# A change to a kernel

A Trainium2 kernel in Tile. Each change is traced through the code before it is run; then its result is given, and at the end why.

## The inputs

From the reference program:

~~~python
D_MODEL = 1024
BATCH = 1
SEQ = 512
DEPTH = 1
D_RNN = 1280
RNN_BLOCKS = 10
RNN_BW = D_RNN // RNN_BLOCKS
CONV_W = 4
LRU_C = 8.0
N_HEADS = 8
HEAD_DIM = 128
D_ATT = N_HEADS * HEAD_DIM
KV_RANK = 256
IDX_HEADS = 8
IDX_DIM = 64
TOPK_MAX = 256
Q_BLOCK = 128
IDX_SCALE = IDX_DIM ** -0.5 * IDX_HEADS ** -0.5
ATT_SCALE = HEAD_DIM ** -0.5
N_GROUPS = 4
EXP_PER_GROUP = 8
N_EXPERTS = N_GROUPS * EXP_PER_GROUP
TOP_K_INNER = 2
D_EXPERT = 512
MOE_BLOCK = 128
N_BRANCH = 2
EPS = 1e-6
SPLITS = (D_RNN, D_RNN, D_ATT, KV_RANK, IDX_HEADS * IDX_DIM, IDX_DIM, IDX_HEADS, N_BRANCH * D_MODEL)
D_IN = sum(SPLITS)
DEPTH_2 = 2
GRID_W = 64
NA_HEADS = 8
NA_HEAD_DIM = 64
NA_WIDTH = NA_HEADS * NA_HEAD_DIM
NA_WIN_ROWS = 8
NA_WIN_COLS = 16
NA_COL_BLOCK = NA_WIN_COLS
NA_KEY_COL_BLOCK = 2 * NA_WIN_COLS
DIFF_HEADS = 4
DIFF_HEAD_DIM = 64
DIFF_QK_WIDTH = DIFF_HEADS * 2 * DIFF_HEAD_DIM
DIFF_V_WIDTH = DIFF_HEADS * 2 * DIFF_HEAD_DIM
MLA_HEADS = 8
MLA_NOPE_DIM = 64
MLA_V_DIM = 64
def setup_inputs(seed=0):
    out = dict(first_inputs(seed))
    for name, value in second_inputs(seed + 1).items():
        if name != "x":
            out[name + "_2"] = value
    return out
def setup_inputs(seed=0):
    import zlib
    import numpy as np
    out = dict(_drawn_inputs(seed))
    spreads = {}
    factors = {'b_mod': 3.206,
     'norm1_g': 5.235,
     'conv_b': 6.79,
     'b_rg_a': 8.0,
     'b_rg_x': 8.0,
     'kv_norm_g': 8.0,
     'norm2_g': 7.306,
     'b_group': 7.373,
     'b_expert': 8.0,
     'final_g': 5.48,
     'b_gate_2': 8.0,
     'na_rpb_2': 8.0,
     'diff_lambda_2': 6.224,
     'diff_subln_g_2': 8.0,
     'mla_q_norm_g_2': 8.0,
     'mla_kv_norm_g_2': 8.0,
     'w_mla_qb_2': 5.013,
     'w_mla_kvb_2': 2.988}
    for name, (base, spread) in spreads.items():
        noise = np.random.default_rng([zlib.crc32(name.encode()), seed]).standard_normal(out[name].shape)
        drawn = base * np.exp(spread * noise) if base else spread * noise
        out[name] = __import__('jax').numpy.asarray(drawn.astype(out[name].dtype))
    for name, factor in factors.items():
        out[name] = (out[name] * factor).astype(out[name].dtype)
    return out
~~~

## The kernel

This version passes the check below. Parts that the changes do not touch are left out, as marked.

~~~python
import math
from contextlib import ExitStack
import numpy as np
import concourse.bass as bass
import concourse.tile as tile
from concourse import mybir
from concourse.bass import ds
F32 = mybir.dt.float32
F32R = mybir.dt.float32r
BF16 = mybir.dt.bfloat16
I32 = mybir.dt.int32
AF = mybir.ActivationFunctionType
OP = mybir.AluOpType
AX = mybir.AxisListType.X
PSUM = bass.MemoryType.PSUM
DRAM = bass.MemoryType.DRAM
T = 512
D = 1024
NEG = -1e30
ALPHA = 4.0 ** 0.25
D_FF = 2816
SHIFT = 20.0
# ... lines 23 to 53 left out
def build(ctx, tc, I, out, dbg=None):
    nc = tc.nc
    V, S, G, PE = nc.vector, nc.scalar, nc.gpsimd, nc.tensor
    cp = ctx.enter_context(tc.tile_pool(name="cp", bufs=1))
    sb = ctx.enter_context(tc.tile_pool(name="sb", bufs=1))
    pp = ctx.enter_context(tc.tile_pool(name="pp", bufs=1, space=PSUM))
    dr = ctx.enter_context(tc.tile_pool(name="dr", bufs=1, space=DRAM))
    load = nc.sync.dma_start
    NB = dict(PG=24, PT=6, SG=5, SA=7, LO=4, RAW=3, WH=3, WL=3, SM=24)
    uid = [0]
    def t_(shape, dt, tag, name):
        uid[0] += 1
        return sb.tile(shape, dt, tag=tag, bufs=NB[tag], name=f"{name}_{uid[0]}")
    def pg(name, dt=F32R, shape=(128, 2, 512)):
        return t_(list(shape), dt, "PG", name)
    def pt_(name, dt=F32R, shape=(128, 2, 512)):
        return t_(list(shape), dt, "PT", name)
    def weave(*streams):
        live = [[g, n, 0] for g, n in streams]
        while live:
            s = min(live, key=lambda e: e[2] / e[1])
            s[2] += 1
            try:
                next(s[0])
            except StopIteration:
                live.remove(s)
# ... lines 80 to 94 left out
    def sg(name, w=512, dt=F32):
        return t_([128, w], dt, "SG", name)
    def sa(name, w=512, dt=F32):
        return t_([128, w], dt, "SA", name)
    def sm(name, w, dt=F32):
        return t_([128, w], dt, "SM", name)
    def mmp(name, tag="mm"):
        uid[0] += 1
        return pp.tile([128, 512], F32, tag=tag, bufs=dict(mm=4, tr=3, po=1)[tag], name=f"{name}_{uid[0]}")
    def trp(name):
        return mmp(name, "tr")
    def const(name, shape, dt=F32):
        return cp.tile(list(shape), dt, name=name)
    def f(ap):
        return ap.bitcast(F32)
    def split(hi, lo, src, eng=None):
        S.copy(hi, src)
        (eng or V).tensor_tensor(lo, src, f(hi), OP.subtract)
    def split_sb(hi, lo, src):
        V.tensor_copy(hi, src)
        V.tensor_tensor(lo, src, f(hi), OP.subtract)
# ... lines 116 to 147 left out
    def rsqrt(v, n):
        y = sm("rsy", n)
        S.activation(y, v, AF.Abs_reciprocal_sqrt)
        t = sm("rst", n)
        V.tensor_tensor(t, y, y, OP.mult)
        V.scalar_tensor_tensor(t, t, -0.5, v, OP.mult, OP.mult)
        V.scalar_tensor_tensor(t, t, 1.5, y, OP.add, OP.mult)
        return t
# ... lines 156 to 170 left out
    def bn_part(src, st=None, j=0, k=1):
        if st is None:
            st = sm("bst", 6 * k)
        V.bn_stats(st[:, 6 * j:6 * j + 6], src)
        return st
    def bn_done(st):
        mv = sm("bmv", 2)
        V.bn_aggr(mv, st.rearrange("p (a b) -> p a b", b=6))
        return mv
    def bn(src, n):
        k = -(-n // 512)
        st = None
        for j in range(k):
            st = bn_part(src[:, j * 512:min(n, j * 512 + 512)], st, j, k)
        return bn_done(st)
    def rms_stat(src, n, eps):
        return rms_of(bn(src, n), eps)
    def rms_of(mv, eps):
        v = sm("msq", 1)
        V.scalar_tensor_tensor(v, mv[:, 0:1], mv[:, 0:1], mv[:, 1:2], OP.mult, OP.add)
        V.tensor_scalar(v, v, eps, None, OP.add)
        return rsqrt(v, 1)
    def ln_stat(mv, v):
        r = rsqrt(v, 1)
        nm = sm("bnm", 1)
        V.scalar_tensor_tensor(nm, mv[:, 0:1], -1.0, r, OP.mult, OP.mult)
        return r, nm
    def transposed(tiles, name, evac):
        w = tiles[0].shape[1]
        for k in range(w // 128):
            b = trp(f"{name}{k}")
            for i in range(4):
                PE.transpose(b[:, i * 128:(i + 1) * 128], tiles[i][:, k * 128:(k + 1) * 128], ident)
            evac(k, b)
    def affine_pages(tiles, gcol, bcol, name):
        pages = []
        def ev(k, b):
            s = sg("aff")
            if bcol is None:
                S.activation(s, b, AF.Copy, scale=gcol[:, k:k + 1])
            else:
                S.activation(s, b, AF.Identity, bias=bcol[:, k:k + 1], scale=gcol[:, k:k + 1])
            p = pg(name)
            split_sb(p[:, 0], p[:, 1], s)
            pages.append(p)
        transposed(tiles, name, ev)
        return pages
    def groups(kt, g):
        n = -(-kt // g)
        base, r = divmod(kt, n)
        o, k = [], 0
        for i in range(n):
            w = base + (1 if i < r else 0)
            o.append((k, w))
            k += w
        return o
    def mm3(ps, l, r, start, stop):
        mmk(ps, [(l, r)], start, stop)
    def mmk(ps, pairs, start, stop):
        for n, (l, r) in enumerate(pairs):
            PE.matmul(ps, l[0], r[1], start=start and n == 0, stop=False)
            PE.matmul(ps, l[1], r[0], start=False, stop=False)
        for n, (l, r) in enumerate(pairs):
            PE.matmul(ps, l[0], r[0], start=False, stop=stop and n == len(pairs) - 1)
    def stacked_k(src, name, view=lambda t: t):
        p = pg(name)
        for m in range(2):
            own, other = slice(64 * m, 64 * m + 64), slice(64 - 64 * m, 128 - 64 * m)
            S.copy(view(p[own, m]), src[own])
            V.tensor_tensor(view(p[other, m]), src[own], f(view(p[own, m])), OP.subtract)
        return p
    def stacked_q(src, name):
        p = pg(name)
        lo = t_([128, 2, 512], F32R, "LO", name)
        for m in range(2):
            own, other = slice(64 * m, 64 * m + 64), slice(64 - 64 * m, 128 - 64 * m)
            S.copy(p[own, m], src[own])
            V.tensor_tensor(lo[own, m], src[own], f(p[own, m]), OP.subtract)
            G.tensor_copy(lo[other, m], f(lo[own, m]))
            G.tensor_copy(p[other, m], f(p[own, m]))
        return p, lo
    def mm_stacked(ps, q, k, m, cols):
        PE.matmul(ps, q[1][:, m, cols], k, start=True, stop=False)
        PE.matmul(ps, q[0][:, m, cols], k, start=False, stop=True)
    class FM:
        def __init__(self, W, xs, base, end, eng=None):
            self.eng = eng
            self.W, self.xs, self.base, self.end = W, xs, base, end
            self.kgs = groups(len(xs), 8)
            self.cur = -1
        def fetch(self, c0):
            gi = (c0 - self.base) // 256
            if gi != self.cur:
# ... lines 264 to 268 left out
                for k0, g in self.kgs:
                    r = t_([128, g, gw], F32, "RAW", "raw")
                    load(r, self.W[k0 * 128:(k0 + g) * 128, g0:g0 + gw].rearrange("(k p) n -> p k n", p=128))
                    self.raws.append(r)
            return c0 - self.g0
        def early(self, cols, name="fm"):
            o = []
            for fm, c0 in cols:
                o0 = fm.fetch(c0)
                hi = t_([128, 8, 128], F32R, "WH", "wh")
                lo = t_([128, 8, 128], F32R, "WL", "wl")
                split(hi, lo, fm.raws[0][:, :, o0:o0 + 128], fm.eng)
                o.append((mmp(name), hi, lo))
            for tk in (slice(0, 256), slice(256, 512)):
                for ps, hi, lo in o:
                    mmk(ps[:, tk], [((hi[:, k], lo[:, k]), (x[:, 0, tk], x[:, 1, tk])) for k, x in enumerate(self.xs)], True, True)
            return [ps for ps, _, _ in o]
        def tile(self, c0, w=128, name="fm"):
            o = self.fetch(c0)
            ps = mmp(name)
            kt = len(self.xs)
            for (k0, g), raw in zip(self.kgs, self.raws):
                hi = t_([128, g, w], F32R, "WH", "wh")
                lo = t_([128, g, w], F32R, "WL", "wl")
                split(hi, lo, raw[:, :, o:o + w], self.eng)
                xs = self.xs[k0:k0 + g]
                mmk(ps[0:w, :], [((hi[:, k], lo[:, k]), (x[:, 0], x[:, 1])) for k, x in enumerate(xs)],
                    k0 == 0, k0 + g == kt)
            return ps
    class TM:
        def __init__(self, kt, W, c0, n, name="tm", lead=0, tail=0):
            self.kt, self.W, self.c0, self.n, self.name, self.lead, self.tail = kt, W, c0, n, name, lead, tail
            gr = 2048 // n
            raws = [(k, min(gr, kt - k)) for k in range(0, kt, gr)] if n == 512 else groups(kt, gr)
            self.pieces = [(k0, k1, g1) for k0, g in raws for k1, g1 in groups(g, 1024 // n)]
            self.size = dict(raws)
            self.raw = {}
            for p in self.pieces[:lead]:
                self.fetch(p[0])
            self.first = None
        def fetch(self, k0):
            n, g = self.n, self.size[k0]
            if k0 not in self.raw:
                self.raw[k0] = t_([128, g, n], F32, "RAW", "raw")
                load(self.raw[k0], self.W[k0 * 128:(k0 + g) * 128, self.c0:self.c0 + n].rearrange("(k p) n -> p k n", p=128))
            return self.raw[k0]
        def piece(self, p, page=None):
            k0, k1, g1 = p
            raw = self.fetch(k0)
            if page is not None:
                hi, lo = page("wh"), page("wl")
            else:
                hi = t_([128, g1, self.n], F32R, "WH", "wh")
                lo = t_([128, g1, self.n], F32R, "WL", "wl")
            split(hi, lo, raw[:, k1:k1 + g1, :])
            return k0 + k1, g1, hi, lo
        def prepare(self):
            if self.first is None:
                self.first = [self.piece(p) for p in self.pieces[:self.lead]]
            return self
        def run(self, xs, evac, nxt=None):
            n, kt = self.n, self.kt
            pss = [None] * 4
            def products(i, k, g, hi, lo):
                if pss[i] is None:
                    pss[i] = mmp(f"{self.name}{i}")
                tk = slice(i * 128, (i + 1) * 128)
                mmk(pss[i][:, 0:n], [((xs[k + m][:, 0, tk], xs[k + m][:, 1, tk]), (hi[:, m], lo[:, m])) for m in range(g)],
                    k == 0, k + g == kt)
            end = len(self.pieces) - self.tail
            self.prepare()
            if self.lead:
                for i in range(4):
# ... lines 342 to 357 left out
    def dense_tm_g(xs, W, c0, n, evac, name="tm", **k):
        yield from TM(len(xs), W, c0, n, name, **k).run(xs, evac)
    def lagging(gen, later, lag=1):
        for _ in gen:
            while len(later) > lag:
                later.pop(0)()
        while later:
            later.pop(0)()
    def dense_tm(*a, **k):
        for _ in dense_tm_g(*a, **k):
            pass
# ... lines 369 to 391 left out
    PLAN = [(1, 1, 1, 1), (0, 0, 0, 0), (1, 1, 0, 0), (1, 1, 1, 1)]
    def mod_weights(j):
        raws = []
        k0 = 0
        while k0 < 8:
            big = PLAN[j][k0 // 2]
            g = 4 if big else 2
            raw = t_([128, g, 2, 256], F32, "RAW" if big else "PT", "raw")
            for t in range(2):
                load(raw[:, :, t], w_mod[k0 * 128:(k0 + g) * 128, t * 1024 + j * 256:t * 1024 + (j + 1) * 256]
# ... lines 402 to 405 left out
    def index_weights(j):
        raw = pg("qiw", F32)
        load(raw, w_in[j * 256:(j + 1) * 256, 3840:4352].rearrange("(k p) n -> p k n", p=128))
        return raw
    def modulation(j, raws):
        acc = sa("macc")
        a2 = acc.rearrange("p (t n) -> p t n", t=2)
        for k in range(8):
            src = raws[k]
            if k == 0:
                V.tensor_scalar(a2, src, csil[:, 0:1], None, OP.mult)
            else:
                V.scalar_tensor_tensor(a2, src, csil[:, k:k + 1], a2, OP.mult, OP.add)
        return acc
    def modulated_input(j, acc):
        ps = trp("modc")
        for m in range(4):
            PE.matmul(ps[:, m:m + 1], acc[:, m * 128:(m + 1) * 128], ones[:, 0:1], start=True, stop=True)
        c2 = slice(2 * j, 2 * j + 2)
        V.tensor_tensor(modc[:, c2], ps[:, 0:2], col["b_mod"][:, c2], OP.add)
# ... lines 426 to 437 left out
    def index_queries(j, raw):
        hi = t_([128, 2, 512], F32R, "WH", "wh")
        lo = t_([128, 2, 512], F32R, "WL", "wl")
        split(hi, lo, raw, G)
        for m in range(4):
            cs = slice(m * 128, m * 128 + 128)
            mmk(qps[m], [((hi[:, t, cs], lo[:, t, cs]), (uT[2 * j + t][:, 0], uT[2 * j + t][:, 1])) for t in range(2)],
                j == 0, j == 3)
# ... lines 446 to 461 left out
    def ev_ckv(i, ps):
        r = rms_stat(ps, 256, 1e-6)
        c = sg("chat", 256)
        S.activation(c, ps, AF.Copy, scale=r)
        chat.append(c)
# ... lines 467 to 469 left out
    ps = fm.tile(4352, 72)
# ... lines 471 to 504 left out
    def top_k(r0, r1):
        for r in range(r0, r1):
            for i in range(1, 4):
                m8 = sm("m8", 8)
                V.max(m8, sel[i])
                V.match_replace(sel[i], m8, sel[i], -3e38)
                yield
        if r1 == 16:
            for i in range(1, 4):
                V.tensor_scalar(sel[i], sel[i], -1e38, NEG, OP.is_gt, OP.mult)
# ... lines 515 to 541 left out
    gate_d = dr.tile([16, 128, 512], F32, name="gate_d")
    gT = []
    def gate(d):
        pga = fma.tile(4424 + 128 * d)
        th = sg("ga")
        S.activation(th, pga, AF.Sigmoid)
        load(gate_d[d], th)
    def rg_first(b, keep):
# ... lines 550 to 555 left out
        ps = fmx.tile(128 * b)
# ... lines 557 to 564 left out
    def rg_gates(b, w2, xc, y, keep):
        wh, wl = w2[:, 0], w2[:, 1]
        pr = trp("rga")
        mm3(pr, (wh[:, 0], wl[:, 0]), (xc[:, 0], xc[:, 1]), True, True)
        pi = trp("rgx")
        mm3(pi, (wh[:, 1], wl[:, 1]), (xc[:, 0], xc[:, 1]), True, True)
        tx = pt_("tx", F32)
        t, gx = tx[:, 0], tx[:, 1]
        S.activation(t, pr, AF.Sigmoid, bias=col["b_rg_a"][:, b:b + 1])
        S.activation(gx, pi, AF.Sigmoid, bias=col["b_rg_x"][:, b:b + 1])
        G.tensor_tensor(gx, gx, y, OP.mult)
        keep.append((b, t, gx))
# ... lines 577 to 595 left out
    def rg_last(b, a, u, gx, y):
# ... lines 597 to 602 left out
        ps = fmg.tile(1280 + 128 * b)
# ... lines 604 to 612 left out
    def rg_lru():
        prev = []
        for g in range(6):
            keep = []
            for n in range(2):
                if g < 5:
# ... lines 619 to 621 left out
                    yield
                if prev:
                    rg_last(*prev[n])
                    yield
                if g < 5:
                    gates()
            if g < 5:
                prev = rg_decay(keep)
                yield
    def chain(*gs):
        for g in gs:
            yield from g
    weave((rg_lru(), 36), (chain(index_scores(), top_k(0, 8)), 50))
    A_d = dr.tile([8, 128, 512], F32, name="A_d")
    fmy = FM(I["w_rnn_out"][0], gT, 0, 1024)
    def branch_a():
        for d in range(8):
            th = sg("ga")
            load(th, gate_d[d])
            pya = fmy.tile(128 * d)
            V.tensor_tensor(th, th, pya, OP.mult)
            load(A_d[d], th)
            yield
    mod_d = dr.tile([4, 1024], F32, name="mod_d")
    def mod_rows(m0, m1):
        for m in range(m0, m1):
# ... lines 648 to 658 left out
            for hf in range(2):
# ... lines 660 to 662 left out
                ps = trp("mrow")
                PE.matmul(ps[0:1, :], ones[:, 0:1], a[:, cs], start=True, stop=True)
                V.tensor_tensor(br[0:1, :], br[0:1, :], ps[0:1, :], OP.add)
                if m == 2:
# ... lines 667 to 679 left out
    P_d = dr.tile([16 * 960], F32, name="P_d")
# ... lines 681 to 685 left out
    E_d = dr.tile([8, 16 * 512 + 64], F32, name="E_d")
# ... lines 687 to 692 left out
    Bd = dr.tile([16, 128, 512], F32, name="Bd")
# ... lines 694 to 698 left out
    for l in range(2):
        lv = sg("lv", 256)
        load(lv, I["diff_lambda_2"][l].rearrange("a b -> (a b)").partition_broadcast(128))
        lp = sg("lp", 128)
        lv4 = lv.rearrange("p (a t b) -> p a t b", a=2, t=2)
# ... lines 704 to 716 left out
    def queries(h):
        ps = fmq.tile(2560 + 128 * h)
        p = pg("qT")
        split(p[:, 0], p[:, 1], ps)
        qT[h] = p
    def gate_b():
        for d in range(10, 16):
            gate(d)
            yield
    att = []
    kv = {}
    def latent_kv(g):
        raw = t_([128, 2, 2, 256], F32, "RAW", "raw")
        for n, nm in enumerate(("w_uk", "w_uv")):
            load(raw[:, n], I[nm][0].rearrange("(k p) h d -> p k (h d)", p=128)[:, :, g * 256:g * 256 + 256])
# ... lines 732 to 735 left out
        for hh in range(2):
            ps = mmp("ak")
            ks = slice(hh * 128, (hh + 1) * 128)
            mmk(ps, [((hi[:, 0, k, ks], lo[:, 0, k, ks]), (cT[k][:, 0], cT[k][:, 1])) for k in range(2)], True, True)
            p = pg("kP")
            split(p[:, 0], p[:, 1], ps)
            kps.append(p)
        for u in range(2):
            ps = mmp("av")
            for m in range(2):
                tk = slice((2 * u + m) * 128, (2 * u + m + 1) * 128)
                mmk(ps[:, m * 256:(m + 1) * 256], [((cT[k][:, 0, tk], cT[k][:, 1, tk]), (hi[:, 1, k], lo[:, 1, k]))
                                                   for k in range(2)], True, True)
            p = pg("vP")
            split(p[:, 0], p[:, 1], ps)
# ... lines 751 to 753 left out
    def att_score(h, i):
# ... lines 755 to 763 left out
        ps = trp("as")
        tk = slice(i * 128, (i + 1) * 128)
        mm3(ps[:, 0:n], (q[:, 0, tk], q[:, 1, tk]), (kP[:, 0, 0:n], kP[:, 1, 0:n]), True, True)
        if i % 2 == 0:
            Pr["bm"] = t_([128, 2, 512], F32, "LO", "bm")
# ... lines 769 to 779 left out
    def att_out(h, j):
        n = 512 - 128 * j
        b = trp("apt")
        for i in range(j, 4):
            PE.transpose(b[:, (i - j) * 128:(i - j + 1) * 128], Pr[h, i][:, j * 128:(j + 1) * 128], ident)
        pt = pt_("pt")
        split(pt[:, 0, 0:n], pt[:, 1, 0:n], b[:, 0:n])
        return lambda: att_products(h, j, pt)
    def att_products(h, j, pt):
        if j == 0:
            Pr["po"] = mmp("ao", "po")
        po, vP = Pr["po"], kv[h // 2][1]
        n = 512 - 128 * j
        hd = slice((h % 2) * 128, (h % 2) * 128 + 128)
        mm3(po[:, j * 128:512], (vP[j][:, 0, hd], vP[j][:, 1, hd]), (pt[:, 0, 0:n], pt[:, 1, 0:n]), j == 0, j == 3)
        if j == 3:
            p = pg("att")
            split(p[:, 0], p[:, 1], po)
            att.append(p)
    weave((pipelined(8, att_score, att_out), 36), (gate_b(), 6), (mod_rows(1, 4), 13))
    fmb = FM(I["w_att_out"][0], att, 0, 1024)
    mT = []
    for d in range(8):
        ps = fmb.tile(128 * d)
        a = sg("A")
        load(a, A_d[d])
        v = sg("mv")
        load(v, gate_d[8 + d])
        V.tensor_tensor(v, v, ps, OP.mult)
        G.tensor_tensor(v, v, a, OP.add)
        p = pg("mT")
        hi, lo = (p[:, n].rearrange("p (c r) -> p r c", r=8) for n in range(2))
        split(hi, lo, v.rearrange("p (r c) -> p r c", r=8))
        mT.append(p)
    def row(name, src):
        t = pg(name, F32, (128, 1024))
        load(t, src.partition_broadcast(128))
        return t
    g1R = row("g1R", mod_d[0])
    carved = [None, 1024]
    def carve(name, shape, dt=F32):
        n = int(np.prod(shape[1:]))
        if carved[1] + n > 1024:
            carved[0], carved[1] = carve_pages.pop(0), 0
        a = carved[0][:, carved[1]:carved[1] + n]
        carved[1] += n
        if len(shape) == 3:
            a = a.rearrange("p (a b) -> p a b", b=shape[2])
        elif len(shape) == 4:
            a = a.rearrange("p (a b c) -> p a b c", b=shape[2], c=shape[3])
        return a if dt == F32 else a.bitcast(dt)
    carve_pages = [pg("carve", F32, (128, 1024))]
    for p in carve_pages:
        G.memset(p[:, 0:1], 0.0)
    h1, h1t = [], []
    xv = I["x"][0].rearrange("(r c) d -> c r d", r=8)
    for i in range(4):
        x = t_([128, 2, 512], F32, "LO", "h1")
        h1t.append(x.rearrange("p t n -> p (t n)"))
        x = [x[:, hf] for hf in range(2)]
        for hf in range(2):
# ... lines 841 to 851 left out
    V.memset(oneb, 1.0)
    sh2R = row("sh2R", mod_d[1])
    sc2R = row("sc2R", mod_d[2])
    u2_d = dr.tile([512, 1024], F32, name="u2_d")
    wge = t_([128, 8, 36], F32, "SG", "wge")
# ... lines 857 to 869 left out
        def ev(i, ps):
            t = sg("mixt")
            V.tensor_tensor(t, ps, g1R[:, cs], OP.mult)
            V.tensor_tensor(h1[i][hf], h1[i][hf], t, OP.add)
            sts[i] = bn_part(h1[i][hf], sts.get(i), hf, 2)
            if hf == 0:
                hss[i] = pt_("u2", F32, (128, 1024))
            G.tensor_tensor(hss[i][:, cs], h1[i][hf], sc2R[:, cs], OP.mult)
            if hf:
                modulated(i)
        return ev
    def modulated(i):
        r = rms_of(bn_done(sts[i]), 1e-6)
        u = hss[i]
        for hf in range(2):
            cs = slice(hf * 512, hf * 512 + 512)
            V.scalar_tensor_tensor(u[:, cs], u[:, cs], r, sh2R[:, cs], OP.mult, OP.add)
        later.append(lambda: logits(i, u))
    def logits(i, u):
# ... lines 889 to 891 left out
        for q in range(2):
# ... lines 893 to 897 left out
            for k in range(4):
                cs = slice(k * 128, k * 128 + 128)
                ks.append(((wgh[:, 4 * q + k], wgl[:, 4 * q + k]), (p[:, 0, cs], p[:, 1, cs])))
        mmk(lg[0:36, i * 128:(i + 1) * 128], ks, True, True)
    for hf in range(2):
        lagging(dense_tm_g(mT, I["w_out"][0], hf * 512, 512, ev_mix(hf), "mix", tail=3 * hf), later, 2)
# ... lines 904 to 912 left out
    def bc(ap, n):
        return ap.unsqueeze(2).to_broadcast([128, 4, n])
    def br(ap, n):
        return ap.unsqueeze(1).to_broadcast([128, 4, n])
    def first_max(vals, n, name, oh):
        mx = carve(name + "m", [128, 4])
        V.tensor_reduce(mx, vals, AX, OP.max)
        V.tensor_tensor(oh, vals, bc(mx, n), OP.is_equal)
        V.tensor_tensor(oh, oh, br(rio[:, 0:n], n), OP.mult)
        ix = carve(name + "i", [128, 4])
        V.tensor_reduce(ix, oh, AX, OP.max)
        V.tensor_tensor(oh, oh, bc(ix, n), OP.is_equal)
        return mx
# ... lines 926 to 957 left out
    CAP = 64
    slot_tiles = [(const(f"tok{n}", [128, w], I32), const(f"ids{n}", [128, w], I32), const(f"gts{n}", [128, w]))
                  for n, w in enumerate((16, 32))]
    def halves(dst, src, paired):
        if not paired:
            return [(dst, src)]
        s2 = src.rearrange("p (j t) -> p t j", t=2)
        return [(dst[0:CAP], s2[0:CAP, 0]), (dst[CAP:128], s2[CAP:128, 1])]
    def slots(tiles, base, paired):
        tok, ids, gt = tiles
# ... lines 968 to 971 left out
        R = pt_("R", F32R, (128, 8, 128))
        n = CAP if paired else 128
        for o in range(0, 128, n):
            V.tensor_tensor(R[:, :, o:o + n], iota[:, 0:n].unsqueeze(1).to_broadcast([128, 8, n]),
# ... lines 976 to 986 left out
        def gates():
            ps = trp("slotg")
            for m in range(8):
                PE.matmul(ps[:, 0:64], R[:, m], payg[:, m // 2, m % 2], start=m == 0, stop=m == 7)
            a = sg("sg", 64)
            V.tensor_copy(a, ps[:, 0:64])
            V.tensor_tensor(a[:, 0:32], a[:, 0:32], a[:, 32:64], OP.add)
            for d, s in halves(gt, a[:, 0:32], paired):
                V.tensor_copy(d, s)
        return tok, ids, gt, gates
    tok0, ids0, gt0, gates0 = slots(slot_tiles[0], 0, True)
    ge = carve("ge", [128, 4, 4])
    V.tensor_tensor(ge, gl, bc(gm, 4), OP.subtract)
    S.activation(ge, ge, AF.Sigmoid, bias=shiftc)
    gw = carve("gw", [128, 4])
    V.tensor_reduce(gw, ge, AX, OP.add)
    gt = carve("gt", [128, 4, 4])
    V.tensor_tensor(gt, ge, goh, OP.mult)
    gs = carve("gs", [128, 4])
    V.tensor_reduce(gs, gt, AX, OP.add)
    V.reciprocal(gw, gw)
    V.tensor_tensor(gw, gw, gs, OP.mult)
    gate = carve("gate", [128, 4, 2])
    ex = carve("ex", [128, 4])
    V.tensor_tensor(ex, m1, m2, OP.subtract)
    for j in range(2):
        S.activation(gate[:, :, j], ex, AF.Sigmoid, scale=1.0 - 2 * j)
        V.tensor_tensor(gate[:, :, j], gate[:, :, j], gw, OP.mult)
    gth = const("gth", [128, 4, 2], F32R)
    gtl = const("gtl", [128, 4, 2], F32R)
    split_sb(gth, gtl, gate)
    for j in range(2):
        for n, val in enumerate((gth, gtl)):
            V.tensor_tensor(payg[:, :, j, 32 * n:32 * n + 32], oh[:, :, j], bc(f(val)[:, :, j], 32), OP.mult)
    gates0()
    def normalizer(gcol, bcol, gvec, bvec, dst):
        gR = row("lng", gvec)
        bR = row("lnb", bvec)
        pages = []
        def norm(i, v, mv, var, later=None):
            r, nm = ln_stat(mv, var)
            if gcol is None:
                eng = V if i == 3 else G
                for cs in (slice(0, 512), slice(512, 1024)):
                    S.activation(v[:, cs], v[:, cs], AF.Identity, bias=nm, scale=r)
                    eng.tensor_tensor(v[:, cs], v[:, cs], gR[:, cs], OP.mult)
                    eng.tensor_tensor(v[:, cs], v[:, cs], bR[:, cs], OP.add)
                    load(dst(i)[:, :, cs], v[:, cs])
                return
            S.activation(v, v, AF.Identity, bias=nm, scale=r)
            if later is None:
                turn(i, v)
            else:
                later.append(lambda: turn(i, v))
        def turn(i, v):
            if not pages:
                pages.extend(pg("xT") for _ in range(8))
            tk = slice(i * 128, (i + 1) * 128)
            for q in range(2):
                b = trp("xt")
                s = sg("xs")
                for k in range(4):
                    PE.transpose(b[:, k * 128:(k + 1) * 128], v[:, (4 * q + k) * 128:(4 * q + k + 1) * 128], ident)
                for k in range(4):
                    kk, c = 4 * q + k, slice(k * 128, k * 128 + 128)
                    S.activation(s[:, c], b[:, c], AF.Identity, bias=bcol[:, kk:kk + 1], scale=gcol[:, kk:kk + 1])
                    split(pages[kk][:, 0, tk], pages[kk][:, 1, tk], s[:, c])
            G.tensor_tensor(v, v, gR, OP.mult)
            G.tensor_tensor(v, v, bR, OP.add)
            load(dst(i), v)
        return norm, pages
    def with_eps(mv, eps):
        v = sm("bvr", 1)
        V.tensor_scalar(v, mv[:, 1:2], eps, None, OP.add)
        return v
    def rows_of(t):
        return lambda i: t[i * 128:(i + 1) * 128, :]
    NG = 2
    xgs = [pg("xg", F32, (128, 1024)) for _ in range(NG)]
    for x in xgs:
        G.memset(x, 0.0)
    def gather(tokc, xg):
        G.indirect_dma_start(out=xg, out_offset=None, in_=u2_d[:, :],
                             in_offset=bass.IndirectOffsetOnAxis(ap=tokc, axis=0), bounds_check=511, oob_is_err=False)
    def hidden(p1, p3):
        hd = sg("hid")
        S.activation(hd, p1, AF.Tanh, scale=0.5)
        V.scalar_tensor_tensor(hd, hd, 1.0, p1, OP.add, OP.mult)
        V.scalar_tensor_tensor(hd, hd, 0.5, p3, OP.mult, OP.mult)
        return hd
    def token_rows(tok, out):
        V.tensor_copy(out[:, 0], tok)
        for i in range(1, 4):
            V.tensor_scalar(out[:, i], out[:, 0], -128.0 * i, None, OP.add)
    def outputs(py, gtc, rows):
        place = sa("place", 512, F32R)
        V.tensor_tensor(place.rearrange("p (i n) -> p i n", n=128), iota[:, 0:128].unsqueeze(1).to_broadcast([128, 4, 128]),
                        rows.unsqueeze(2).to_broadcast([128, 4, 128]), OP.is_equal)
        y = pt_("y", F32, (128, 1024))
        yh = pt_("yh", F32R, (128, 1024))
        yl = pt_("yl", F32R, (128, 1024))
        for m in range(2):
            cs = slice(m * 512, m * 512 + 512)
            V.scalar_tensor_tensor(y[:, cs], py[m], gtc, g2R[:, cs], OP.mult, OP.mult)
            split(yh[:, cs], yl[:, cs], y[:, cs])
        def combine():
            for i in range(4):
                for m in range(2):
                    cs = slice(m * 512, m * 512 + 512)
                    ps = trp("cmb")
                    pl = place[:, i * 128:(i + 1) * 128]
                    PE.matmul(ps, pl, yl[:, cs], start=True, stop=False)
                    PE.matmul(ps, pl, yh[:, cs], start=False, stop=True)
                    V.tensor_tensor(h1[i][m], h1[i][m], ps, OP.add)
                    yield
        return combine()
    def tokens(tokc, xg):
        gather(tokc, xg)
        xh = pt_("xh", F32R, (128, 8, 128))
        xl = pt_("xl", F32R, (128, 8, 128))
        for q in range(2):
            b = trp("xgt")
            for k in range(4):
                PE.transpose(b[:, k * 128:(k + 1) * 128], xg[:, (4 * q + k) * 128:(4 * q + k + 1) * 128], ident)
            split(xh[:, 4 * q:4 * q + 4], xl[:, 4 * q:4 * q + 4], b.rearrange("p (k n) -> p k n", n=128))
        return xh, xl
    def expert_in(W1, W3, xh, xl):
        pss = []
        for W in (W1, W3):
            ps = mmp("e1")
            for q in range(4):
                raw = t_([128, 2, 512], F32, "RAW", "w13")
                load(raw, W[q * 256:(q + 1) * 256, :].rearrange("(k p) n -> p k n", p=128))
                hi = t_([128, 2, 512], F32R, "WH", "wh")
                lo = t_([128, 2, 512], F32R, "WL", "wl")
                split(hi, lo, raw)
                mmk(ps, [((xh[:, 2 * q + k], xl[:, 2 * q + k]), (hi[:, k], lo[:, k])) for k in range(2)],
                    q == 0, q == 3)
            pss.append(ps)
        return hidden(*pss)
    def expert_out(hd, W2):
        b = trp("hdt")
        for k in range(4):
            PE.transpose(b[:, k * 128:(k + 1) * 128], hd[:, k * 128:(k + 1) * 128], ident)
        hp = pt_("hp")
        split(hp[:, 0], hp[:, 1], b)
        py = [mmp("e2") for _ in range(2)]
        for k in range(4):
            raw = t_([128, 1024], F32, "RAW", "w2r")
            load(raw, W2[k * 128:(k + 1) * 128, :])
            hi = t_([128, 1024], F32R, "WH", "wh")
            lo = t_([128, 1024], F32R, "WL", "wl")
            split(hi, lo, raw)
            for m in range(2):
                cs = slice(m * 512, m * 512 + 512)
                ks = slice(k * 128, k * 128 + 128)
                mm3(py[m], (hp[:, 0, ks], hp[:, 1, ks]), (hi[:, cs], lo[:, cs]), k == 0, k == 3)
        return py
    def pair_tokens(j):
        xg = xgs[j % NG]
        gather(tok0[:, j:j + 1], xg)
        xT = pt_("xx", F32, (128, 8, 128))
        cols = xg.rearrange("p (a j) -> p j a", j=8)
        for q in range(2):
            b = trp("xgt")
            for k in range(4):
                PE.transpose(b[:, k * 128:(k + 1) * 128], cols[:, 4 * q + k], ident)
            (V.tensor_copy if q else S.copy)(xT[:, 4 * q:4 * q + 4].rearrange("p k n -> p (k n)"), b)
        return xT
    def both(ps, lhs, rhs, start, stop):
        for h in range(2):
            hs = slice(CAP * h, CAP * h + CAP)
            PE.matmul(ps[hs], lhs[:, hs], rhs[h], start=start, stop=stop)
    def pair_in(j, xT, beside):
        pss = []
        for nm in ("moe_w1", "moe_w3"):
            W = [I[nm][0, 2 * j + h].rearrange("(p a) n -> p a n", a=8) for h in range(2)]
            ps = mmp("e1")
            for q in range(4):
                ws = []
                for h in range(2):
                    raw = t_([128, 2, 512], F32, ("PG", "PG", "WH", "WL")[q], "w13")
                    load(raw, W[h][:, 2 * q:2 * q + 2])
                    ws.append(raw)
                for k in range(2):
                    both(ps, xT[:, 2 * q + k], [w[:, k] for w in ws], q + k == 0, q + k == 4)
                next(beside, None)
            pss.append(ps)
        return hidden(*pss)
    def pair_loads(j):
        W = [I["moe_w2"][0, 2 * j + h].rearrange("(p a) n -> p a n", a=4) for h in range(2)]
        ws = []
        for k in range(4):
            for h in range(2):
                raw = pg("w2r", F32, (128, 1024))
                load(raw, W[h][:, k])
                ws.append(raw)
        return ws
    def pair_out(j, hd, ws):
        b = trp("hdt")
        cols = hd.rearrange("p (a j) -> p j a", j=4)
        for k in range(4):
            PE.transpose(b[:, k * 128:(k + 1) * 128], cols[:, k], ident)
        hp = sg("hp")
        S.copy(hp, b)
        py = [mmp("e2") for _ in range(2)]
        for k in range(4):
            for m in range(2):
                cs = slice(m * 512, m * 512 + 512)
                both(py[m], hp[:, k * 128:k * 128 + 128], [w[:, cs] for w in ws[2 * k:2 * k + 2]], k == 0, k == 3)
        return outputs(py, gt0[:, j:j + 1], rows0[:, :, j])
    def nav_weights(l):
        return TM(8, I["w_in_2"][l], 1024, 512, "nav", lead=3)
    g2R = row("g2R", mod_d[3])
    xres = [dr.tile([512, 1024], F32, name=f"xres{n}") for n in range(4)]
    most = nc.values_load(cnti[0:1, 0:1], min_val=0, max_val=512,
                          skip_runtime_bounds_check_because="a count of at most 512 tokens")
    def more(base):
        with tc.If(most > base):
            tok, ids, gt, gates = slots(slot_tiles[1], base, False)
            gates()
            with tc.For_i(0, 32, 1) as e:
                tk = sm("tkc", 1, I32)
                V.tensor_copy(tk, tok[:, ds(e, 1)])
                gc = sm("gtc", 1)
                V.tensor_copy(gc, gt[:, ds(e, 1)])
                rows = sm("tkr", 4).rearrange("p (i n) -> p i n", n=1)
                token_rows(tk, rows)
                def w(nm):
                    return I[nm][0, ds(e, 1)].rearrange("o k n -> (o k) n")
                hd = expert_in(w("moe_w1"), w("moe_w3"), *tokens(tk, xgs[0]))
                for _ in outputs(expert_out(hd, w("moe_w2")), gc, rows[:, :, 0]):
                    pass
            if base + 128 < T:
                more(base + 128)
    rows0 = const("rows0", [128, 4, 16])
    token_rows(tok0, rows0)
    nav_tm = None
    beside = iter(())
    prev = None
    xs = pair_tokens(0)
    for j in range(17):
        hd = None
        if j < 16:
            hd = pair_in(j, xs, beside)
        if j < 15:
            xs = pair_tokens(j + 1)
        if prev is not None:
            for _ in beside:
                pass
            ws = pair_loads(j - 1)
            if j == 16:
                fgR = row("fgR", I["final_g"])
            beside = pair_out(j - 1, prev, ws)
        prev = hd
    for _ in beside:
        pass
    more(CAP)
    nav_tm = nav_weights(0)
    nav_tm.prepare()
    def softmax_row(ps, scale, dst, n=512):
        mx = sm("mx", 1)
        V.tensor_reduce(mx, ps, AX, OP.max)
        V.tensor_scalar(mx, mx, -scale, -SHIFT, OP.mult, OP.add)
        su = sm("su", 1)
        S.activation(dst, ps, AF.Sigmoid, bias=mx, scale=scale, accum_out=su)
        V.reciprocal(su, su)
        return su
    def p_transposed(Ps, j, name):
        b = trp(name)
        for i in range(4):
            PE.transpose(b[:, i * 128:(i + 1) * 128], Ps[i][:, j * 128:(j + 1) * 128], ident)
        p = pt_("pt")
        split(p[:, 0], p[:, 1], b)
        return p
    def rope_rows(t, sl, half, tab, nh, i0, ni):
        x1 = t[:, :, :, sl:sl + half]
        x2 = t[:, :, :, sl + half:sl + 2 * half]
        cs = tab[:, 0, i0:i0 + ni].unsqueeze(2).to_broadcast([128, ni, nh, half])
        sn = tab[:, 1, i0:i0 + ni].unsqueeze(2).to_broadcast([128, ni, nh, half])
        w = ni * nh * half
        tmp = [sg(f"rp{k}", w).rearrange("p (i h d) -> p i h d", i=ni, h=nh) for k in range(2)]
        V.tensor_tensor(tmp[0], x2, sn, OP.mult)
        V.tensor_tensor(tmp[1], x1, sn, OP.mult)
# ... lines 1271 to 1274 left out
    def layer(l, xT, nav_tm, x_in, x_mid, x_out):
        w_in2 = I["w_in_2"][l]
        m_d = dr.tile([8, 128, 512], F32, name=f"m_d{l}")
        t_d = dr.tile([24, 128, 512], F32, name=f"t_d{l}")
# ... lines 1279 to 1281 left out
        def na_qk(j):
            ps = fq.tile(128 * j)
            naq.append(stacked_q(ps, "naq"))
            ps = fk.tile(512 + 128 * j)
            nak.append(stacked_k(ps.rearrange("p (c r) -> p c r", r=8), "nak", lambda t: t.rearrange("p (r c) -> p c r", c=64)))
        nav = {}
        def ev_nav(i, ps):
            p = pg("nav")
            split(p[:, 0], p[:, 1], ps)
            nav[i * 128] = p
        for _ in nav_tm.run(xT, ev_nav):
            pass
        for o in (64, 192, 320):
# ... lines 1295 to 1300 left out
        def na_score(u, _):
# ... lines 1302 to 1313 left out
            for m in range(2):
                n = 2 * n2 + m
                ks = min(max(16 * n - 8, 0), 32)
                tk = slice(n * 128, n * 128 + 128)
                mm_stacked(ps3[:, m], q, kv[:, :, ks:ks + 32], h % 2, tk)
                off = (16, 8, 8, 0)[n]
                bv = bt.rearrange("p (r c) -> p r c", c=64)[:, :, off:off + 32]
# ... lines 1321 to 1330 left out
            P = sa("naP")
# ... lines 1332 to 1335 left out
        def na_av(u, _):
            b = trp("napt")
            for c in range(4):
                PE.transpose(b[:, c * 128:(c + 1) * 128], nP[u][:, c * 128:(c + 1) * 128], ident)
            pt = pt_("napt")
            split(pt[:, 0], pt[:, 1], b)
            return lambda: na_products(u, pt)
        def na_products(u, pt):
# ... lines 1344 to 1348 left out
            for m in range(2):
                n = 2 * n2 + m
                ks = min(max(16 * n - 8, 0), 32) * 8
                mmk(po[0:64, n * 128:(n + 1) * 128],
                    [((nav[ks + 128 * c][:, 0, hc], nav[ks + 128 * c][:, 1, hc]),
                      (pt[:, 0, (2 * m + c) * 128:(2 * m + c + 1) * 128],
                       pt[:, 1, (2 * m + c) * 128:(2 * m + c + 1) * 128])) for c in range(2)], True, True)
            if n2:
                if h % 2 == 0:
# ... lines 1358 to 1365 left out
        def gate(b, d):
            ps = fgs[b].tile(3744 + 1024 * b + 128 * d)
            th = sg("bg")
            c = l * 24 + b * 8 + d
            S.activation(th, ps, AF.Sigmoid, bias=col["b_gate"][:, c:c + 1])
            return th
        def gates(b, dst, ds_=range(8)):
            for d in ds_:
                load(t_d[dst + d], gate(b, d))
                yield
        def branch(b, xs, src, mT=None):
            fb = FM(I["w_branch_2"][l, b], xs, 0, 1024)
            for d in range(8):
                th = sg("tl")
                load(th, t_d[src + d])
                pb = fb.tile(128 * d)
# ... lines 1382 to 1399 left out
                def ev_df(i, ps, t4=t4):
                    S.copy(t4[i], ps)
# ... lines 1402 to 1405 left out
                def ev_t(k, b, pages=pages, nm=nm):
                    pages.append(stacked_q(b, nm) if nm == "dfq" else stacked_k(b, nm))
# ... lines 1408 to 1410 left out
            def ev_dv(i, ps):
                p = pg("dfv")
                split(p[:, 0], p[:, 1], ps)
                dfv.append(p)
# ... lines 1415 to 1418 left out
        def df_score(h, i):
            q, kk = qk[0][h], qk[1][h]
            tk = slice(i * 128, (i + 1) * 128)
            if i % 2 == 0:
                dP[h, i // 2] = pt_("dfP", F32)
            es = []
            for m in range(2):
                ps = trp("dfs")
                mm_stacked(ps, q, kk[:, m], m, tk)
                e = sa("dfe") if m else dP[h, i // 2][:, i % 2]
                su = softmax_row(ps, 0.125, e)
# ... lines 1430 to 1434 left out
        def df_av(h, j):
            pt = p_transposed([dP[h, i // 2][:, i % 2] for i in range(4)], j, "dfpt")
            return lambda: df_products(h, j, pt)
        def df_products(h, j, pt):
            if j == 0:
                dP["po"] = mmp("dfo", "po")
            po = dP["po"]
            hc = slice(h * 128, h * 128 + 128)
            mm3(po, (dfv[j][:, 0, hc], dfv[j][:, 1, hc]), (pt[:, 0], pt[:, 1]), j == 0, j == 3)
            if j == 3:
                sq = sa("dfsq")
                S.activation(sq, po, AF.Square)
                o = sa("dfoc")
                S.copy(o, po)
                return lambda: df_norm(o, sq)
        def df_norm(o, sq):
            pm = trp("dfm")
            PE.matmul(pm, ones, sq, start=True, stop=True)
            V.tensor_scalar(sq, pm, 1.0 / 128, 1e-6, OP.mult, OP.add)
            y = sa("dfr")
# ... lines 1455 to 1463 left out
        def mla_project_q(filler):
            chat = []
            def ev_cq(i, ps):
                r = rms_stat(ps, 384, 1e-6)
                c = sg("cq", 384)
                S.activation(c, ps, AF.Copy, scale=r)
                chat.append(c)
            yield from dense_tm_g(xT, w_in2, 3072, 384, ev_cq, "mcq")
            next(filler)
            yield
            lat["cqT"] = affine_pages(chat, col["qng"][:, 3 * l:3 * l + 3], None, "cqT")
# ... lines 1475 to 1478 left out
            def ev_ckv(i, ps):
                r = rms_stat(ps[:, 0:256], 256, 1e-6)
                c = sg("ckv", 256)
                S.activation(c, ps[:, 0:256], AF.Copy, scale=r)
                chat2.append(c)
                S.copy(krt[:, i * 32:(i + 1) * 32], ps[:, 256:288])
# ... lines 1485 to 1498 left out
        def mla_kv():
# ... lines 1500 to 1502 left out
            for tt in (1, 0):
                raw = t_([128, 2, 8, 64], F32, "RAW", "raw")
                for k in range(2):
                    load(raw[:, k], wkv[:, k, tt])
# ... lines 1507 to 1509 left out
                for i in range(4):
                    ps = mmp("mkv")
                    tk = slice(i * 128, (i + 1) * 128)
                    for k in range(2):
                        if tt:
                            mm3(ps, (ckT[k][:, 0, tk], ckT[k][:, 1, tk]), (hi[:, k], lo[:, k]), k == 0, k == 1)
                        else:
                            mm3(ps, (hi[:, k, tk], lo[:, k, tk]), (ckT[k][:, 0], ckT[k][:, 1]), k == 0, k == 1)
                    if tt:
                        p = pg("mv", shape=(128, 8, 2, 64))
# ... lines 1520 to 1526 left out
        def mla_q(hg):
            qbs = [pg("qb", F32, (128, 2, 384)) for _ in range(2)]
            qb = [qbs[i // 2][:, i % 2] for i in range(4)]
            def ev_qb(i, ps):
                S.copy(qb[i], ps)
            yield from dense_tm_g(lat["cqT"], I["w_mla_qb_2"][l], hg * 384, 384, ev_qb, "qb")
            for i in range(2):
                rope_rows(qbs[i].rearrange("p i (h d) -> p i h d", d=96), 64, 16, rope16, 4, 2 * i, 2)
            lat["qb", hg] = qb
            yield
        mla_out = []
        mP = {}
        def mla_qk(h):
            krP, kf4, qb = lat["krP"], lat["kf"], lat["qb", h // 4]
            b = trp("qbt")
            for j in range(4):
                PE.transpose(b[0:96, j * 128:(j + 1) * 128], qb[j][:, (h % 4) * 96:(h % 4 + 1) * 96], ident)
            q = pt_("mq")
            split(q[0:96, 0], q[0:96, 1], b[0:96])
            kk = pt_("mk")
            load(f(kk[0:64]), f(kf4[h // 2][64 * (h % 2):64 * (h % 2) + 64]))
            load(f(kk[64:96]), f(krP[64:96]))
            mP["qk", h] = q, kk
        def mla_score(h, i):
# ... lines 1551 to 1554 left out
            q, kk = mP["qk", h]
            tk = slice(i * 128, (i + 1) * 128)
            ps = mmp("ms")
            mm3(ps, (q[0:96, 0, tk], q[0:96, 1, tk]), (kk[0:96, 0], kk[0:96, 1]), True, True)
            if i % 2 == 0:
                mP["e"] = t_([128, 2, 512], F32, "LO", "me")
# ... lines 1561 to 1567 left out
        def mla_av(h, j):
            pt = p_transposed([mP[h, i] for i in range(4)], j, "mpt")
            return lambda: mla_products(h, j, pt)
        def mla_products(h, j, pt):
# ... lines 1572 to 1574 left out
            def small():
                PE.matmul(po[0:64], mv[j][:, h, 0], pt[:, 1], start=False, stop=False)
            if j:
                small()
# ... lines 1579 to 1603 left out
        def residual(xs, W, src, name, norm, nxt=None):
# ... lines 1605 to 1611 left out
                def ev(i, ps, cs=cs, hf=hf):
                    v = vs[i]
                    V.scalar_tensor_tensor(v[:, cs], v[:, cs], ALPHA, ps, OP.mult, OP.add)
                    sts[i] = bn_part(v[:, cs], sts.get(i), hf, 2)
                    if hf:
                        mv = bn_done(sts[i])
                        norm(i, v, mv, with_eps(mv, 1e-5), later)
# ... lines 1619 to 1627 left out
        for j in range(22):
            pgt = first.pop(0) if j < 2 else fgt.tile(128 * j)
# ... lines 1630 to 1632 left out
            pup = first.pop(0) if j < 1 else fup.tile(D_FF + 128 * j)
# ... lines 1634 to 1638 left out
        if l == 0:
            return xT, residual(hid, I["w_ffn_out_2"][l], x_mid, "ffo", norm, nxt=lambda: nav_weights(1))
        residual(hid, I["w_ffn_out_2"][l], x_mid, "ffo", norm)
    lat0 = {}
    norm, xT = normalizer(col["ln_in_g"], col["ln_in_b"], I["ln_in_g_2"], I["ln_in_b_2"], rows_of(xres[0]))
    for i in range(4):
# ... lines 1645 to 1647 left out
        S.activation(sq, a, AF.Square, accum_out=ms)
        V.tensor_tensor(a, a, fgR, OP.mult)
        mv = bn(a, 1024)
        v = sm("msq", 1)
        V.tensor_scalar(v, ms, 1e-5 / 1024, 1e-11, OP.mult, OP.add)
        V.tensor_tensor(v, v, mv[:, 1:2], OP.add)
        norm(i, a, mv, v)
    xT, nav_tm = layer(0, xT, nav_tm, xres[0], xres[1], rows_of(xres[2]))
    o4 = out.rearrange("o (r c) d -> c (o r) d", r=8)
    layer(1, xT, nav_tm, xres[2], xres[3], lambda i: o4[16 * i:16 * i + 16])
_NAMES = ['x', 'c', 'w_mod', 'b_mod', 'norm1_g', 'w_in', 'conv_w', 'conv_b', 'w_rg_a', 'b_rg_a', 'w_rg_x', 'b_rg_x',
          'lru_lambda', 'kv_norm_g', 'w_uk', 'w_uv', 'w_rnn_out', 'w_att_out', 'w_out', 'norm2_g', 'w_group', 'b_group',
          'w_expert', 'b_expert', 'moe_w1', 'moe_w3', 'moe_w2', 'final_g', 'ln_in_g_2', 'ln_in_b_2', 'w_in_2', 'b_gate_2',
          'na_rpb_2', 'diff_lambda_2', 'diff_subln_g_2', 'mla_q_norm_g_2', 'mla_kv_norm_g_2', 'w_mla_qb_2',
          'w_mla_kvb_2', 'w_branch_2', 'w_out_2', 'ln1_g_2', 'ln1_b_2', 'w_ffn_in_2', 'w_ffn_out_2', 'ln2_g_2', 'ln2_b_2']
def kernel(**inputs):
    import concourse.bacc as _bacc
    from concourse.bass_utils import run_bass_kernel_spmd as _run
    nc = _bacc.Bacc("TRN2", target_bir_lowering=False, num_devices=1, dynamic_dma_scratch_size=4096)
    arrays, aps = {}, {}
    def add(key, a):
        a = np.ascontiguousarray(a)
        arrays[f"in_{key}_dram"] = a
        aps[key] = nc.dram_tensor(f"in_{key}_dram", a.shape, mybir.dt.from_np(a.dtype), kind="ExternalInput").ap()
# ... lines 1672 to 1675 left out
    out = nc.dram_tensor("out_0_dram", (1, T, D), F32, kind="ExternalOutput").ap()
# ... lines 1677 to 1681 left out
~~~

## The check

Each version is built for the chip and then run in the instruction-level simulator with its race detector on. The run must end, and the outputs must be finite and agree with the reference within bounds. A version can fail by a data race, a semaphore race, a deadlock, NaN or inf, wrong values, a read of memory that it has not written, or a refusal by the build. The simulator fills memory that was never written with NaN and refuses most reads of bytes that still belong to an earlier tile. Tile gives a tile its slot at its first write; tiles of one tag take their slots in the order in which the code first writes them, while other ready work may be reordered; a deadlock over slots is found when the kernel is built. The race detector takes semaphore waits and drains, with what follows from them, as order. Queue order serves between TensorE's matmuls and transposes, except in the row-tile case below; on another engine it does not order a compute instruction's write after an earlier compute instruction's read, whatever the distance. It also counts as data races, when nothing orders them, two engines on one PSUM bank and 32-partition quadrant, reads included; two matmuls from different row tiles of one tiling mode into one bank and quadrant; and two Pool instructions in which different Q7 cores both read or both write the same 16 partitions, the cores being counted from each operand's start partition. A wait on an engine's compute instruction covers its earlier compute instructions. Most reads of SBUF or PSUM bytes last written under another tensor's name are refused, padding included.

## Change 1, to the kernel above

~~~diff
--- before.py
+++ after.py
@@ -1115,7 +1115,7 @@
         for W in (W1, W3):
             ps = mmp("e1")
             for q in range(4):
-                raw = t_([128, 2, 512], F32, "RAW", "w13")
+                raw = pg("w13", F32)
                 load(raw, W[q * 256:(q + 1) * 256, :].rearrange("(k p) n -> p k n", p=128))
                 hi = t_([128, 2, 512], F32R, "WH", "wh")
                 lo = t_([128, 2, 512], F32R, "WL", "wl")
@@ -1132,7 +1132,7 @@
         split(hp[:, 0], hp[:, 1], b)
         py = [mmp("e2") for _ in range(2)]
         for k in range(4):
-            raw = t_([128, 1024], F32, "RAW", "w2r")
+            raw = pg("w2r", F32, (128, 1024))
             load(raw, W2[k * 128:(k + 1) * 128, :])
             hi = t_([128, 1024], F32R, "WH", "wh")
             lo = t_([128, 1024], F32R, "WL", "wl")
@@ -1237,13 +1237,13 @@
             ws = pair_loads(j - 1)
             if j == 16:
                 fgR = row("fgR", I["final_g"])
+                nav_tm = nav_weights(0)
+                more(CAP)
             beside = pair_out(j - 1, prev, ws)
         prev = hd
+    nav_tm.prepare()
     for _ in beside:
         pass
-    more(CAP)
-    nav_tm = nav_weights(0)
-    nav_tm.prepare()
     def softmax_row(ps, scale, dst, n=512):
         mx = sm("mx", 1)
         V.tensor_reduce(mx, ps, AX, OP.max)
~~~

### Trace

1. The hunks, in order.
 - Hunk 1: in `expert_in`, `raw` moves from tag RAW to tag PG by `pg("w13", F32)`, shape (128, 2, 512), 4 KiB per partition.
 - Hunk 2: in `expert_out`, `raw` moves to PG with shape (128, 1024), also 4 KiB.
 - Hunk 3: at j == 16, `nav_weights(0)` and `more(CAP)` now stand after `pair_loads(15)` and `fgR`, before `pair_out(15)`. `nav_tm.prepare()` stands before the last drain of `beside`. Among the tags touched: RAW, PG, WH, WL, SG, SA, SM, PT, mm, tr.

2. Hunks 1 and 2, shapes. `load(raw, W[q * 256:...].rearrange("(k p) n -> p k n", p=128))` fills [128, 2, 512], the default of `pg`. `W2[k * 128:(k + 1) * 128, :]` fills [128, 1024]. Both are whole writes before `split(hi, lo, raw)`. ScalarE and VectorE read F32 from SBUF as before, so no operand changes kind.

3. RAW across `more`. TM has kt=8, n=512, so gr=4 and raws are (0,4), (4,4). Pieces are (0,0,2), (0,2,2), (4,0,2), (4,2,2). With lead=3 the fetches are k0=0, 0, 4: two RAW tiles of 8 KiB. They live until `prepare` and `run`, holding two of three slots during `more`. Would the expert loop starve on RAW? After hunks 1 and 2 neither `expert_in` nor `expert_out` asks for RAW. `tokens`, `outputs` and the printed part of `slots` use PT, SA, SG and PSUM only. Part of `slots` is left out; nothing printed there takes RAW, and one slot stays free.

4. PG across `more`. Held: `xgs` 1 (`xgs[0]`), `g2R` 1, `fgR` 1, eight `ws` of pair 15, and the carve page (`carve_pages` begins with one). That is 12 of 24 from the printed lines. One loop trip writes 8 w13 and 4 w2r pages. Each is freed by its own `split`, which waits on nothing later than the trip itself. Could a w13 page need a `ws` slot, which frees only in `pair_out(15)` after the loop? With about 12 free, q=0 of trip 0 takes a free slot, and so does k=3 of trip 31 after earlier releases. Long-lived `xgs` already sit among rotating pages in the pair loop, so slots come from a free pool rather than a strict ring. Left-out lines would have to pin some ten more pages for starvation.

5. SG, PT, mm and SM. `prev` (hid of pair 15) holds one SG slot of five over `more`; `gates` takes one and `hidden` one per trip. At j == 16, `for _ in beside: pass` has emptied pair 14's combine, so place, yh and yl of pair 14 are released. `more` needs R, then xh, xl, hp, y, yh, yl; the first ones free as they are consumed. PSUM mm gives e1, e1, e2, e2 out of four, with nothing held: pair 15's e1 banks were read by `hidden`.

6. Values. Does pair 15 get lost or counted twice? `pair_out(15)` is still called, and its generator is drained by the final `for _ in beside`. `more` adds to `h1` through the same VectorE `tensor_tensor`, before pair 15 instead of after. Addition order alone differs, which moves rounding. `gather` in `more` writes `xgs[0]`; its previous reader was `pair_tokens(14)`, and pair 15 used `xgs[1]` already copied into `xT`. So nothing of pair 15 is overwritten.

7. Names. `nav_tm = None` is replaced at j == 16, which range(17) reaches with `prev` set, so `nav_tm.prepare()` finds a TM. `more`, `rows0` and `token_rows` are defined earlier.

8. Tiles written before and read after the conditional block include `ws`, `hd` and the nav raws. Is a pending load across the loop new in kind? `fgR` was loaded before `more` and read after it already, and Tile tracks every load with its own waits. If the branch is not taken, `ws` and the raws are still written outside it.

9. `prepare` before the drain. It takes three WH and three WL tiles, all slots of each. The remaining `combine` uses `trp`, `place`, yl, yh and `h1`; none asks for WH or WL. `pair_out(15)` has issued all its products before `prepare`. Up to `run` the old code held the same six, so no cycle arises.

10. Weighing. No fault found. The riskiest new access is PG allocation inside the loop while eight `ws` wait for `pair_out(15)`; `NB = dict(PG=24,...)` against 12 counted closes it. The RAW hazard is closed by `raw = pg("w13", F32)`. The unseen lines of `slots` leave some doubt. The forecast is a pass.

Verdict before the run: it passes the check (chance of passing: 85 in 100).

### Result

The version deadlocked.

~~~text
DeadlockException: Deadlock detected!
Tile raw_2154_9905 (needed by I-9906, InstDMACopy from kernel.py::271) is waiting for a slot of tag 'RAW' of pool 'sb' (bufs=3); all of that tag's slots are held by raw_1781_8301, raw_1782_8303, raw_2148_9864.
Tile rb_1783_8306 (needed by I-8305, BassTileConditionalBlock from kernel.py::1205) is waiting for a slot of tag 'SG' of pool 'sb' (bufs=5); only 1 of that tag's slots is held (by hid_1747_8195), but this control-flow block can't start until as many are free as its body uses.
If the tiles on a line above must be live at the same time, raise bufs= for their tag or give some of them another tag.
  line 1677, in kernel: with tile.TileContext(nc) as tc, ExitStack() as ctx:
~~~

## Trying a fix

The SG line is the root: `rb_1783_8306`, in the conditional block, waits although `hid_1747_8195` holds only 1 of 5 slots. `hid` is pair 15's `hd`, released by the transposes in `pair_out(15)`, which the change put after `more(CAP)`. Their `hdt` bank also follows the block's `tr` tiles, so neither side starts. The RAW line (3 of 3) is likely its consequence: 1781 and 1782 match the nav raws.
A repair must empty the block's tags first. Draining `pair_out(15)` before `more` frees SG, SA and PT; `prepare` must follow, since it fills WH and WL. PG likely has the same slip: twelve pages at each of four levels make 48 of 24, while `fgR` stays held. PT is empty there.

~~~diff
--- before.py
+++ after.py
@@ -1116,5 +1116,5 @@
             ps = mmp("e1")
             for q in range(4):
-                raw = pg("w13", F32)
+                raw = pt_("w13", F32)
                 load(raw, W[q * 256:(q + 1) * 256, :].rearrange("(k p) n -> p k n", p=128))
                 hi = t_([128, 2, 512], F32R, "WH", "wh")
@@ -1133,5 +1133,5 @@
         py = [mmp("e2") for _ in range(2)]
         for k in range(4):
-            raw = pg("w2r", F32, (128, 1024))
+            raw = pt_("w2r", F32, (128, 1024))
             load(raw, W2[k * 128:(k + 1) * 128, :])
             hi = t_([128, 1024], F32R, "WH", "wh")
@@ -1239,10 +1239,10 @@
                 fgR = row("fgR", I["final_g"])
                 nav_tm = nav_weights(0)
-                more(CAP)
             beside = pair_out(j - 1, prev, ws)
         prev = hd
-    nav_tm.prepare()
     for _ in beside:
         pass
+    more(CAP)
+    nav_tm.prepare()
     def softmax_row(ps, scale, dst, n=512):
         mx = sm("mx", 1)
~~~

Before the block, `hid`, `place`, `yh` and `yl` are released, and WH and WL are not yet taken by `prepare`. The nav raws still cross the block in two RAW slots, while the printed body takes no RAW. In PT, `xh` and `xl` leave four of six slots for rotating w13 pages, and `hp` leaves five for w2r, all 4 KiB. Left-out lines of `slots` that take RAW or PG are the remaining risk; a pass is likely. Chance of passing: 86 in 100.

The patched version passed the check.

The pass confirms that the printed order no longer deadlocks, in the check and not on a chip. The patch cures the fault, but gives up running `more(CAP)` ahead of `pair_out(15)` and `prepare` ahead of the drain. The early `nav_weights(0)` and the expert raws off RAW are kept. The move from PG to PT was not tested alone, so the suspected PG shortage is not proven; nor is the reading of the RAW line. That a repair must empty the block's tags was too strict: of each tag, as many slots must be free as the body takes for the tiles that it first writes.

## Why change 1 failed

The deciding rule comes from the message: a conditional block "can't start until as many are free as its body uses", so a slot that the body needs, and that is released only by work which must follow the block, blocks it for good. Before the change, `pair_out(15)` and the drain of `beside` preceded `more(CAP)`, and `nav_weights(0)` followed it, so no such slot was held.

On a chip. The build stops while the instructions are being ordered, so no program exists and nothing reaches a chip.

The trace in hindsight. Step 5 went wrong. It saw the fact, "`prev` (hid of pair 15) holds one SG slot of five over `more`", but then counted tiles one at a time: "`gates` takes one and `hidden` one per trip". It assumed that the block draws slots as its instructions run. `with tc.If(most > base):` is scheduled as one unit, so its whole demand counts at its start.

The printed code shows the size of that demand. `more` nests for bases 64, 192, 320 and 448, and each level takes `sg("sg", 64)` and `sg("hid")`: at least eight SG tiles for five slots, besides `rb` from a left-out line. The demand cannot exceed the tag's five slots, since the patched version starts with the same SG tiles in the body; the message shows that the four which `hid` left free were too few. It also shows that `b = trp("hdt")` stands after the block.

Step 4 counts PG trip by trip in the same way. Whether 24 pages would have sufficed for the block stays open, because the patched version takes those pages from PT. Step 10's "No fault found" rests on these counts and falls with step 5. Step 3's claim that the loop asks for no RAW holds for the printed lines; the nav raws stay pinned for as long as the block cannot start, since the splits of `prepare` that read them queue behind the block's WH and WL tiles.

To carry over. When a Tile control-flow block is moved ahead of the last reader of a live tile, compare the slots that the whole body uses of each tag with those free at its start. Check too whether that reader needs a tag that the block takes first.
